# A change to a kernel

A Trainium2 kernel in raw Bass. Each change is traced through the code before it is run; then its result is given, and at the end why.

## The inputs

From the reference program:

~~~python
D_MODEL = 1024
BATCH = 1
SEQ = 256
DEPTH = 2
MEM_LEN = 256
CONV_DIM = 512
CONV_WIDTH = 3
MLA_HEADS = 8
QK_NOPE_DIM = 64
QK_ROPE_DIM = 32
V_HEAD_DIM = 64
Q_RANK = 384
KV_RANK = 256
ROPE_BASE = 10000.0
Q_BLOCK = 128
XATTN_HEADS = 4
XATTN_HEAD_DIM = D_MODEL // XATTN_HEADS
N_EXPERTS = 64
TOP_K = 8
N_GROUPS = 8
TOPK_GROUPS = 4
EXPERT_DIM = 256
SHARED_DIM = 256
ROUTE_SCALE = 2.5
LN_EPS = 1e-5
RMS_EPS = 1e-6
DEEPNORM_ALPHA = (2 * DEPTH) ** 0.25
DEEPNORM_BETA = (8 * DEPTH) ** -0.25
IN_SPLIT_SIZES = (CONV_DIM, CONV_DIM, CONV_DIM, Q_RANK, KV_RANK, QK_ROPE_DIM, D_MODEL, D_MODEL)
IN_DIM = 3 * CONV_DIM + Q_RANK + KV_RANK + QK_ROPE_DIM + 2 * D_MODEL
kernel_name = 'hybrid_conv_mla_memxattn_moe_deepnorm'
~~~

The reference program's inputs, by name, type and shape:

~~~text
x: float32 [1, 256, 1024]
mem: float32 [1, 256, 1024]
positions: int32 [1, 256]
w_in: float32 [2, 1024, 4256]
w_conv: float32 [2, 3, 1, 512]
w_conv_out: float32 [2, 512, 1024]
q_norm: float32 [2, 384]
w_uq: float32 [2, 384, 768]
kv_norm: float32 [2, 256]
w_uk: float32 [2, 256, 512]
w_uv: float32 [2, 256, 512]
w_attn_out: float32 [2, 512, 1024]
w_mix_out: float32 [2, 1024, 1024]
ln1_g: float32 [2, 1024]
ln1_b: float32 [2, 1024]
w_xq: float32 [2, 1024, 1024]
w_xk: float32 [2, 1024, 1024]
w_xv: float32 [2, 1024, 1024]
w_xo: float32 [2, 1024, 1024]
ln2_g: float32 [2, 1024]
ln2_b: float32 [2, 1024]
w_router: float32 [2, 1024, 64]
router_bias: float32 [2, 64]
w_gate: float32 [2, 64, 1024, 256]
w_up: float32 [2, 64, 1024, 256]
w_down: float32 [2, 64, 256, 1024]
ws_gate: float32 [2, 1024, 256]
ws_up: float32 [2, 1024, 256]
ws_down: float32 [2, 256, 1024]
ln3_g: float32 [2, 1024]
ln3_b: float32 [2, 1024]
~~~

## The kernel

This version passes the check below. Parts that the changes do not touch are left out, as marked.

~~~python
from contextlib import ExitStack
import numpy as np
import concourse.bass as bass
from concourse import mybir
ALU = mybir.AluOpType
ACT = mybir.ActivationFunctionType
AX_X = mybir.AxisListType.X
F32 = mybir.dt.float32
F32R = mybir.dt.float32r
I32 = mybir.dt.int32
P = 128
D_MODEL = 1024
SEQ = 256
DEPTH = 2
MEM_LEN = 256
# ... lines 16 to 19 left out
ROPE = 32
HALF_ROPE = ROPE // 2
QK = NOPE + ROPE
V_DIM = 64
# ... lines 24 to 27 left out
X_DIM = D_MODEL // X_HEADS
EXPERTS = 64
TOP_K = 8
GROUPS = 8
TOP_GROUPS = 4
EXPERT_DIM = 256
# ... lines 34 to 39 left out
TT = SEQ // P
KC = D_MODEL // P
# ... lines 42 to 51 stand in the diff
IN_B, IN_C, IN_H = 0, CONV_DIM, 2 * CONV_DIM
IN_Q = 3 * CONV_DIM
# ... lines 54 to 56 left out
STAGES = [
# ... lines 58 to 62 left out
WORK = 4
# ... lines 64 to 67 left out
JOBS = dict(STAGES)
SETUP_USES = 1
BANK_USES = [len(range(b, n_jobs, WORK)) for b in range(WORK)]
def job(stage, i=0):
    assert i < JOBS[stage]
    n = FIRST_JOB[stage] + i
    return n % WORK, SETUP_USES + n // WORK + 1
LOADS = ["cq", "ckv_uv", "c", "h", "b", "uq_uk", "ga0", "ga1", "gb0", "gb1", "conv_out", "attn_out",
         "mix0", "mix1", "xk0", "xk1", "xq0", "xq1", "xv0", "xv1", "xo0", "xo1", "shared", "down_router"]
DENSE_USES = len(LOADS) // RING
# ... lines 78 to 86 left out
def build_trunk(nc, x, mem, positions, w_in, w_conv, w_conv_out, q_norm, w_uq, kv_norm, w_uk, w_uv,
                w_attn_out, w_mix_out, ln1_g, ln1_b, w_xq, w_xk, w_xv, w_xo, ln2_g, ln2_b,
                w_router, router_bias, w_gate, w_up, w_down, ws_gate, ws_up, ws_down, ln3_g, ln3_b, out):
    with ExitStack() as ctx:
        def sb(name, shape, dt=F32):
            return ctx.enter_context(nc.sbuf_tensor(name, shape, dt))
        def sem(name):
# ... lines 94 to 105 stand in the diff
        iota = sb("iota", [P, SLOTS])
        par_all = sb("par_all", [P, DEPTH, N_PAR])
        par = sb("par", [P, N_PAR])
        cos = sb("cos", [P, TT, HALF_ROPE])
        sin = sb("sin", [P, TT, HALF_ROPE])
# ... lines 111 to 116 stand in the diff
            if len(shape) == 2:
                return v.rearrange("p (a b) -> p a b", a=shape[0])
            if len(shape) == 3:
                return v.rearrange("p (a b c) -> p a b c", a=shape[0], b=shape[1])
            return v
        K = 1024
# ... lines 123 to 136 left out
        S = view(6 * K, HEADS, 3 * P)
# ... lines 138 to 146 left out
        xV = view(4 * K, TT, D_MODEL)
        xqT = view(6 * K, KC, SEQ)
        xS = view(8 * K, X_HEADS, TT * MEM_LEN)
# ... lines 150 to 199 stand in the diff
        x_loaded = sem("x_loaded")
        mem_loaded = sem("mem_loaded")
# ... lines 202 to 208 left out
        slot_loaded = [sem(f"slot_loaded{s}") for s in range(RING)]
        ahead_loaded = sem("ahead_loaded")
        filled = [sem(f"filled{b}") for b in range(WORK)]
        taken = [sem(f"taken{b}") for b in range(WORK)]
# ... lines 213 to 218 stand in the diff
        max_ready = sem("max_ready")
# ... lines 220 to 228 left out
        ln_applied = sem("ln_applied")
# ... lines 230 to 232 left out
        chosen_ready = sem("chosen_ready")
# ... lines 234 to 244 stand in the diff
        gather_ready = [sem("gather_ready_a"), sem("gather_ready_b")]
# ... lines 246 to 251 stand in the diff
            eng.wait_ge(s, value)
            eng.sem_inc(passed, 1)
        def ordered(eng, s):
            n, last = [0], [None]
            def step(ins):
                n[0] += 1
                last[0] = (s, n[0])
                return ins.then_inc(s, 1)
# ... lines 260 to 262 left out
            def take(ins, l, stage, i=0):
                b, k = job(stage, i)
                return tell(ins, taken[b], l * BANK_USES[b] + k)
            def settle():
                if last[0]:
                    eng.wait_ge(*last[0])
# ... lines 269 to 274 left out
        def wait_filled(eng, l, stage, i=0):
            b, n = job(stage, i)
            eng.wait_ge(filled[b], l * BANK_USES[b] + n)
            return work[b]
        def wait_taken(eng, l, stage, count=None, first=0):
            last = {}
            for i in range(first, JOBS[stage] if count is None else first + count):
                b, n = job(stage, i)
                last[b] = n
            for b, n in last.items():
# ... lines 285 to 290 stand in the diff
            x2, m2 = x.rearrange("o s d -> (o s) d"), mem.rearrange("o s d -> (o s) d")
            sp.dma_start(mem_sb, m2.rearrange("(t p) d -> p t d", p=P)).then_inc(mem_loaded, 16)
            sp.dma_start(X[:, :, :], x2.rearrange("(t p) d -> p t d", p=P)).then_inc(x_loaded, 16)
            sp.wait_ge(small_loaded, SMALL_LOADS * 16)
            sp.wait_ge(consts_ready, 1)
# ... lines 296 to 356 left out
            more, start = sp.alloc_register("sp_rounds"), sp.alloc_register("sp_start")
            with sp.Fori(0, DEPTH) as l:
                base = sp.value_load(bodies[0:1, bass.ds(l, 1)], min_val=0, max_val=4 * BODIES * DEPTH)
# ... lines 360 to 366 stand in the diff
                        load_ln(l, ln1_g, ln1_b, 0)
                    for dst, src in sources(name, l, s):
                        sp.dma_start(dst, src).then_inc(slot_loaded[s], 16)
                load_ln(l, ln2_g, ln2_b, 1)
                def load_gate_up(dst, expert, loaded):
                    at = bass.ds(expert, 1)
                    for h, w in enumerate((e_gate, e_up)):
                        sp.dma_start(dst[:, h * SLOT // 2:(h + 1) * SLOT // 2].rearrange("p (k n) -> p k n", k=KC),
                                     w[at].rearrange("o p k f -> (o p) k f")).then_inc(loaded, 16)
                def load_down(s, pair_first):
                    for e in range(2):
                        sp.dma_start(chunks(s, 2, D_MODEL, e * SLOT // 2),
                                     e_down[bass.ds(pair_first + e, 1)].rearrange("o p k d -> (o p) k d")
                                     ).then_inc(slot_loaded[s], 16)
                first = sp.snap(l * EXPERTS)
                for e in range(2):
# ... lines 383 to 397 stand in the diff
                load_down(5, first + 2)
                def load_pair(l, i, j, pairs, gate_up=True):
# ... lines 400 to 417 stand in the diff
                    alone(sp, routing_ready, l + 1)
                    sp.reg_load(more, rounds[0:1, bass.ds(l, 1)])
                load_ln(l, ln3_g, ln3_b, 2)
            out_tiles = out.rearrange("o (t p) d -> p (o t) d", p=P)
            sp.wait_ge(layer_done, DEPTH)
            sp.dma_start(out_tiles[:, 0, :], X[:, 0, :]).then_inc(out_stored, 16)
            sp.wait_ge(ln_applied, 3 * DEPTH + 1)
            sp.dma_start(out_tiles[:, 1, :], X[:, 1, :]).then_inc(out_stored, 16)
            sp.wait_ge(out_stored, 32)
        @block.gpsimd
        def _(pool):
            step, tell, take, settle, restart = ordered(pool, pool_order)
# ... lines 430 to 462 left out
            with pool.Fori(0, DEPTH) as l:
# ... lines 464 to 466 left out
                for which in range(3):
# ... lines 468 to 478 left out
                    for half in range(2):
                        pool.wait_ge(norm_ready[half], l * 6 + 2 * which + 4)
                    pool.wait_ge(ln_loaded, (l * 3 + which + 1) * 32)
# ... lines 482 to 484 left out
                    for t in range(TT):
                        ins = pool.tensor_tensor(X[:, t, :], X[:, t, :], gb[:, 1, :], ALU.add)
                        if t == 0:
# ... lines 488 to 493 stand in the diff
            seen = {}
# ... lines 495 to 512 left out
            def wait_load(uses, name):
                n = LOADS.index(name)
                pe.wait_ge(slot_loaded[n % RING], (uses + (n // RING + 1)) * 32)
                return n % RING
            def accumulate(dst, pairs, l=None, arriving=None):
                for k, (a, b) in enumerate(pairs):
                    if arriving and k % 2 == 0:
                        bank, n = job(arriving, k // 2)
                        if n > seen.get(bank, -1):
                            pe.wait_ge(taken[bank], l * BANK_USES[bank] + n)
# ... lines 523 to 530 stand in the diff
                for c in range(2):
# ... lines 532 to 534 left out
                mm.then_inc(filled[b], 1)
# ... lines 536 to 553 left out
            def by_feature(l, stage, i, src, weights, at=0, arriving=None):
                w = open_job(l, stage, i)
                k = weights.shape[1]
                for m in range(2):
                    cols = slice(at + m * P, at + (m + 1) * P)
# ... lines 559 to 561 left out
                return mm
# ... lines 563 to 569 stand in the diff
                    by_token(l, "cq", t, t, XT, chunks(s, KC, Q_RANK), Q_RANK, arriving="xT0")
                s = wait_load(uses, "ckv_uv")
                for t in range(TT):
                    by_token(l, "ckv", t, t, XT, chunks(s, KC, KV_RANK + ROPE), KV_RANK + ROPE)
                for name in ("c", "h", "b"):
                    s = wait_load(uses, name)
# ... lines 576 to 705 left out
                for t in range(TT):
                    for half in range(2):
                        for c in range(2):
                            mm = pe.matmul(moe_sum[2 * t + half][:, :], sharedT[:, c, t * P:(t + 1) * P],
# ... lines 710 to 796 stand in the diff
                with pe.Fori(0, more) as r:
                    with pe.Fori(start, BODIES) as i:
                        expert_body(pe.snap(base + r * BODIES + i))
                    pe.reg_mov(start, 0)
# ... lines 801 to 809 stand in the diff
            act.dma_start(pos_i[:, :], positions.rearrange("o (t p) -> p (o t)", p=P),
# ... lines 811 to 838 left out
            with act.Fori(0, DEPTH) as l:
# ... lines 840 to 904 left out
                for h in range(X_HEADS):
                    act.wait_ge(xmax_ready, l * X_HEADS + (h + 1))
                    w = wait_filled(act, l, "xscores", h)
                    for t in range(TT):
                        cols = slice(t * MEM_LEN, (t + 1) * MEM_LEN)
# ... lines 910 to 924 left out
                take(act.activation(score, w[:, 0:TT * P].rearrange("p (t e) -> p t e", t=TT)[:, :, 0:EXPERTS], ACT.Sigmoid),
                     l, "router")
# ... lines 927 to 958 stand in the diff
                restart()
        @block.vector
        def _(dve):
            step, tell, take, settle, restart = ordered(dve, dve_order)
            def then(ins):
                step(ins)
                settle()
# ... lines 966 to 972 left out
            for t in range(TT):
                for half in range(2):
                    cols = slice(half * BANK, (half + 1) * BANK)
# ... lines 976 to 997 left out
            def add_and_normalize(l, stage, which):
                dve.wait_ge(ln_applied, l * 3 + which + 1)
                for i in range(4):
# ... lines 1001 to 1003 left out
                    ins = dve.scalar_tensor_tensor(out=X[:, t, cols], in0=X[:, t, cols], scalar=ALPHA, in1=w[:, :],
# ... lines 1005 to 1049 left out
            with dve.Fori(0, DEPTH) as l:
# ... lines 1051 to 1186 left out
                    take(dve.tensor_copy(xpT[:, h, :, :], w[:, :].rearrange("p (m t) -> p m t", m=2)), l, "xpT", h)
# ... lines 1188 to 1231 left out
                then(dve.tensor_tensor(weight, score, chosen, ALU.mult))
# ... lines 1233 to 1254 stand in the diff
                then(dve.tensor_copy(bodies_f[:, 0:1], bodies[:, bass.ds(l, 1)]))
# ... lines 1256 to 1303 stand in the diff
        "w_attn_out", "w_mix_out", "ln1_g", "ln1_b", "w_xq", "w_xk", "w_xv", "w_xo", "ln2_g", "ln2_b",
# ... lines 1305 to 1320 left out
~~~

## The check

Each version is built for the chip and then run in the instruction-level simulator with its race detector on. The run must end, and the outputs must be finite and agree with the reference within bounds. A version can fail by a data race, a semaphore race, a deadlock, NaN or inf, wrong values, a read of memory that it has not written, or a refusal by the build. The simulator fills memory that was never written with NaN and refuses most reads of bytes that still belong to an earlier tile. The race detector takes semaphore waits and drains, with what follows from them, as order. Queue order serves between TensorE's matmuls and transposes, except in the row-tile case below; on another engine it does not order a compute instruction's write after an earlier compute instruction's read, whatever the distance. It also counts as data races, when nothing orders them, two engines on one PSUM bank and 32-partition quadrant, reads included; two matmuls from different row tiles of one tiling mode into one bank and quadrant; and two Pool instructions in which different Q7 cores both read or both write the same 16 partitions, the cores being counted from each operand's start partition. A wait on an engine's compute instruction covers its earlier compute instructions. Most reads of SBUF or PSUM bytes last written under another tensor's name are refused, padding included.

## Change 1, to the kernel above

~~~diff
--- before.py
+++ after.py
@@ -42,10 +42,13 @@
 BANK = 512
 SLOT = KC * BANK
 RING = 6
-SLOTS = 64
+SLOTS = 32
 PAIRS = EXPERTS // 2
-BODIES = PAIRS // 2
-PADDED = EXPERTS + 4
+BATCH = 4
+BODY_PAIRS = 2 * BATCH
+BODIES = PAIRS // BODY_PAIRS
+RING_USES = BODY_PAIRS // 2
+PADDED = EXPERTS + 2 * BATCH
 MASKED = -1e30
 FAR = 1e4
 TAKEN = 3e30
@@ -94,12 +97,11 @@
             return ctx.enter_context(nc.semaphore(name))
         ring = sb("ring", [P, RING, SLOT])
         X = sb("X", [P, TT, D_MODEL])
-        XT = sb("XT", [P, KC, SEQ])
         memT = sb("memT", [P, KC, MEM_LEN])
-        arena = sb("arena", [P, 18 * 1024])
-        out_hi = sb("out_hi", [P, D_MODEL], F32R)
-        out_lo = sb("out_lo", [P, D_MODEL], F32R)
-        selT = sb("selT", [P, 2, SEQ], F32R)
+        pos = sb("pos", [P, PADDED, TT])
+        gates = sb("gates", [P, PADDED, TT])
+        gated = sb("gated", [P, BATCH, P])
+        slot_gate = sb("slot_gate", [P, 2, BATCH])
         ident = sb("ident", [P, P])
         earlier = sb("earlier", [P, P])
         mask = sb("mask", [P, 3 * P])
@@ -111,6 +113,36 @@
         small = sb("small", [P, 96])
         rounds = sb("rounds", [1, DEPTH], I32)
         bodies = sb("bodies", [1, DEPTH + 1], I32)
+        pos_i = sb("pos_i", [P, TT], I32)
+        pos_f = small[:, 0:2]
+        sumsq = small[:, 2:6]
+        rstd = small[:, 6:10]
+        row_max = small[:, 10:26].rearrange("p (h t) -> p h t", t=TT)
+        row_sum = small[:, 26:42].rearrange("p (h t) -> p h t", t=TT)
+        moments = small[:, 54:58]
+        ln_rstd = small[:, 90:92]
+        ln_shift = small[:, 92:94]
+        group_score = small[:, 58:74]
+        group_rank = small[:, 74:90]
+        top8 = sb("top8", [P, TT, 8])
+        gate_sum = sb("gate_sum", [P, TT])
+        busiest = sb("busiest", [P, 4])
+        bodies_f = sb("bodies_f", [1, 2])
+        penalty = sb("penalty", [P, TT * GROUPS])
+        stats = sb("stats", [P, TT, 12])
+        minus_half = sb("minus_half", [P, 1])
+        inv_freq = sb("inv_freq", [P, HALF_ROPE])
+        with nc.sbuf_tensor("XT", [P, KC, SEQ], F32) as XT, nc.sbuf_tensor("arena", [P, 18 * 1024], F32) as arena:
+            pass
+        sel = sb("sel", [P, BATCH, 2, TT, SLOTS], F32R)
+        sel_gate = sb("sel_gate", [P, BATCH, 2, TT, SLOTS])
+        selT = sb("selT", [P, 2, BATCH, P], F32R)
+        sb("below_out", [P, 10 * 1024])
+        out_hi = sb("out_hi", [P, D_MODEL], F32R)
+        out_lo = sb("out_lo", [P, D_MODEL], F32R)
+        sb("below_x", [P, 2 * 1024])
+        x_lo = sb("x_lo", [P, TT, D_MODEL], F32R)
+        x_hi = sb("x_hi", [P, TT, D_MODEL], F32R)
         def view(at, *shape):
             n = int(np.prod(shape))
             v = arena[:, at:at + n]
@@ -150,50 +182,26 @@
         xpT = view(10 * K, X_HEADS, 2, SEQ)
         xoT = view(12 * K, KC, SEQ)
         centred = view(2 * K, TT, D_MODEL)
-        xg = [view(2 * K + b * K, KC, P) for b in range(2)]
-        sel = [view(4 * K + b * 256, TT, P) for b in range(2)]
-        act_gate = view(5 * K - 512, EXPERT_DIM)
-        hid = view(5 * K - 256, EXPERT_DIM)
-        hidT = view(5 * K, 2, P)
-        sharedT = view(5 * K + 256, 2, SEQ)
-        shared_act = view(6 * K, 2, SEQ)
-        score = view(6 * K + 512, TT, EXPERTS)
-        biased = view(6 * K + 640, TT, EXPERTS)
-        masked = view(6 * K + 768, TT, EXPERTS)
-        marked = view(6 * K + 896, TT, EXPERTS)
-        chosen = view(7 * K, TT, EXPERTS)
-        weight = view(7 * K + 128, TT, EXPERTS)
-        gates = view(7 * K + 256, TT, PADDED)
-        pos = view(7 * K + 256 + 2 * PADDED, TT, PADDED)
-        top2 = view(7 * K + 768, TT * GROUPS, 8)
-        cmp_a = view(8 * K, TT * GROUPS, GROUPS)
-        cmp_b = view(8 * K + 128, TT * GROUPS, GROUPS)
-        before_group = view(8 * K + 256, GROUPS, GROUPS)
-        ones = view(8 * K + 640, P)
-        gpair = [view(8 * K + 768 + 4 * b, TT, 2) for b in range(2)]
-        ahead = view(9 * K, 2, SLOT)
+        sharedT = view(2 * K, 2, SEQ)
+        shared_act = view(2 * K + 512, 2, SEQ)
+        score = view(3 * K, TT, EXPERTS)
+        biased = view(3 * K + 128, TT, EXPERTS)
+        masked = view(3 * K + 256, TT, EXPERTS)
+        marked = view(3 * K + 384, TT, EXPERTS)
+        chosen = view(3 * K + 512, TT, EXPERTS)
+        weight = view(3 * K + 640, TT, EXPERTS)
+        top2 = view(3 * K + 768, TT * GROUPS, 8)
+        cmp_a = view(3 * K + 896, TT * GROUPS, GROUPS)
+        cmp_b = view(4 * K, TT * GROUPS, GROUPS)
+        before_group = view(4 * K + 128, GROUPS, GROUPS)
+        ones = view(4 * K + 256, P)
+        xg = [view(2 * K + b * 4 * K, KC, BATCH * P) for b in range(2)]
+        ahead = view(6 * K, 2, SLOT)
+        act_gate = view(12 * K, EXPERT_DIM)
+        hid = view(12 * K + 256, EXPERT_DIM)
+        hidT = view(12 * K + 512, 2, P)
         mem_sb = view(0, TT, D_MODEL)
         ang = view(2 * K, 8, TT * HALF_ROPE)
-        pos_i = sb("pos_i", [P, TT], I32)
-        pos_f = small[:, 0:2]
-        sumsq = small[:, 2:6]
-        rstd = small[:, 6:10]
-        row_max = small[:, 10:26].rearrange("p (h t) -> p h t", t=TT)
-        row_sum = small[:, 26:42].rearrange("p (h t) -> p h t", t=TT)
-        moments = small[:, 54:58]
-        ln_rstd = small[:, 90:92]
-        ln_shift = small[:, 92:94]
-        group_score = small[:, 58:74]
-        group_rank = small[:, 74:90]
-        top8 = sb("top8", [P, TT, 8])
-        gate_sum = sb("gate_sum", [P, TT])
-        slot_gate = sb("slot_gate", [P, 2])
-        busiest = sb("busiest", [P, 4])
-        bodies_f = sb("bodies_f", [1, 2])
-        penalty = sb("penalty", [P, TT * GROUPS])
-        stats = sb("stats", [P, TT, 12])
-        minus_half = sb("minus_half", [P, 1])
-        inv_freq = sb("inv_freq", [P, HALF_ROPE])
         work = [ctx.enter_context(nc.psum_tensor(f"work{b}", [P, BANK], F32)) for b in range(WORK)]
         moe_sum = [ctx.enter_context(nc.psum_tensor(f"moe_sum{b}", [P, BANK], F32)) for b in range(4)]
         passed = sem("passed")
@@ -213,6 +221,8 @@
         act_order = sem("act_order")
         dve_order = sem("dve_order")
         pool_order = sem("pool_order")
+        x_hi_ready = sem("x_hi_ready")
+        x_split_ready = sem("x_split_ready")
         squares_ready = sem("squares_ready")
         qk_ready = sem("qk_ready")
         conv_ready = sem("conv_ready")
@@ -234,11 +244,14 @@
         routing_ready = sem("routing_ready")
         shared_down = sem("shared_down")
         sel_ready = sem("sel_ready")
+        sel_gate_ready = sem("sel_gate_ready")
         gate_up_done = sem("gate_up_done")
         silu_ready = sem("silu_ready")
         hid_ready = sem("hid_ready")
-        selT_filled = sem("selT_filled")
+        gated_filled = sem("gated_filled")
+        gated_ready = sem("gated_ready")
         selT_ready = sem("selT_ready")
+        slot_gate_ready = sem("slot_gate_ready")
         hidT_filled = sem("hidT_filled")
         hidT_ready = sem("hidT_ready")
         gather_filled = [sem("gather_filled_a"), sem("gather_filled_b")]
@@ -246,6 +259,7 @@
         down_filled = [sem("down_filled_0"), sem("down_filled_1")]
         hi_ready = [sem("hi_ready_0"), sem("hi_ready_1")]
         lo_ready = [sem("lo_ready_0"), sem("lo_ready_1")]
+        straight_done = sem("straight_done")
         scattered = sem("scattered")
         out_stored = sem("out_stored")
         def alone(eng, s, value):
@@ -285,6 +299,10 @@
                 eng.wait_ge(taken[b], l * BANK_USES[b] + n)
         def chunks(slot, k, n, at=0):
             return ring[:, slot, at:at + k * n].rearrange("p (k n) -> p k n", k=k)
+        def in_chunks(x, t):
+            return x[:, t, :].rearrange("p (q c) -> p c q", c=KC)
+        def by_chunk(x, t):
+            return x[:, t, :].rearrange("p (c q) -> p c q", c=KC)
         block = ctx.enter_context(nc.Block())
         @block.sync
         def _(sp):
@@ -360,7 +378,7 @@
                 for n, name in enumerate(LOADS):
                     s = n % RING
                     if n < RING:
-                        alone(sp, down_filled[1] if s % 3 == 2 else gate_up_done, base * 2 + 1)
+                        alone(sp, down_filled[1] if s % 3 == 2 else gate_up_done, base * BODY_PAIRS + (1 + s // 3))
                     else:
                         wait_read(l, n - RING)
                     if name == "xq1":
@@ -383,15 +401,14 @@
                     wait_read(l, len(LOADS) - RING + e)
                     sp.sem_inc(slot_loaded[e], 32)
                     load_gate_up(ring[:, e, :], first + (4 + e), slot_loaded[e])
+                b, n = job("xpT", JOBS["xpT"] - 1)
+                alone(sp, filled[b], l * BANK_USES[b] + n)
+                load_gate_up(ahead[:, 0, :], first, ahead_loaded)
                 wait_read(l, len(LOADS) - RING + 2)
                 load_down(2, first)
                 wait_read(l, len(LOADS) - RING + 3)
+                load_gate_up(ahead[:, 1, :], first + 1, ahead_loaded)
                 load_gate_up(ring[:, 3, :], first + 2, slot_loaded[3])
-                b, n = job("xT2", JOBS["xT2"] - 1)
-                alone(sp, filled[b], l * BANK_USES[b] + n)
-                alone(sp, ln_applied, l * 3 + 3)
-                for e in range(2):
-                    load_gate_up(ahead[:, e, :], first + e, ahead_loaded)
                 wait_read(l, len(LOADS) - RING + 4)
                 load_gate_up(ring[:, 4, :], first + 3, slot_loaded[4])
                 wait_read(l, len(LOADS) - RING + 5)
@@ -400,18 +417,18 @@
                     pair_first = sp.snap(l * EXPERTS + i * 4 + 2 * j)
                     for e in range(2):
                         if gate_up:
-                            sp.wait_ge(gate_up_done, pairs + j)
+                            sp.wait_ge(gate_up_done, pairs + (j + 1))
                             load_gate_up(ring[:, 3 * j + e, :], pair_first + e, slot_loaded[3 * j + e])
-                    sp.wait_ge(down_filled[1], pairs + j)
+                    sp.wait_ge(down_filled[1], pairs + (j + 1))
                     load_down(3 * j + 2, pair_first)
-                pairs = sp.snap((base + 1) * 2)
+                pairs = sp.snap(base * BODY_PAIRS + 2)
                 load_pair(l, 1, 0, pairs, gate_up=False)
                 load_pair(l, 1, 1, pairs)
                 sp.reg_mov(more, 1)
                 sp.reg_mov(start, 2)
                 with sp.Fori(0, more) as r:
-                    with sp.Fori(start, BODIES) as i:
-                        pairs = sp.snap((base + r * BODIES + i) * 2)
+                    with sp.Fori(start, PAIRS // 2) as i:
+                        pairs = sp.snap((base + r * BODIES) * BODY_PAIRS + i * 2)
                         for j in range(2):
                             load_pair(l, i, j, pairs)
                     sp.reg_mov(start, 0)
@@ -488,6 +505,11 @@
                             step(ins)
                         else:
                             ins.then_inc(ln_applied, 1)
+                    if which == 1:
+                        for t in range(TT):
+                            pool.wait_ge(x_hi_ready, l * TT + (t + 1))
+                            pool.tensor_tensor(by_chunk(x_lo, t), in_chunks(X, t), by_chunk(x_hi, t).bitcast(F32),
+                                               ALU.subtract).then_inc(x_split_ready, 1)
                 restart()
         @block.tensor
         def _(pe):
@@ -523,8 +545,8 @@
                             seen[bank] = n
                     mm = pe.matmul(dst, a, b, start=(k == 0), stop=(k == len(pairs) - 1))
                 return mm
-            pe.sem_inc(gate_up_done, 1)
-            pe.sem_inc(down_filled[1], 1)
+            pe.sem_inc(gate_up_done, 2)
+            pe.sem_inc(down_filled[1], 2)
             pe.wait_ge(ident_ready, 1)
             pe.wait_ge(mem_loaded, 16)
             for b in range(WORK):
@@ -563,7 +585,7 @@
             more, start = pe.alloc_register("pe_rounds"), pe.alloc_register("pe_start")
             with pe.Fori(0, DEPTH) as l:
                 base = pe.value_load(bodies[0:1, bass.ds(l, 1)], min_val=0, max_val=4 * BODIES * DEPTH)
-                uses = pe.snap(base + l * DENSE_USES)
+                uses = pe.snap(base * RING_USES + l * DENSE_USES)
                 transpose_norm(l, "xT0", 0)
                 s = wait_load(uses, "cq")
                 for t in range(TT):
@@ -710,87 +732,106 @@
                                       w_down_sb[:, c, half * BANK:(half + 1) * BANK],
                                       start=(c == 0), stop=False, skip_group_check=True)
                 mm.then_inc(shared_down, 1)
-                def transpose_sel(b, gathers, first=False):
-                    pe.wait_ge(sel_ready, gathers + l)
-                    if not first:
-                        pe.wait_ge(gather_ready[1], gathers - 1)
+                def gather(c, bank):
+                    dst = work[bank][:, :].rearrange("p (k t s) -> p k t s", t=TT, s=SLOTS)
                     for t in range(TT):
-                        pe.transpose(work[3][:, t * P:(t + 1) * P], sel[b][:, t, :], ident[:, :])
-                    for t in range(TT):
-                        mm = pe.matmul(work[3][:, SEQ:SEQ + 2], sel[b][:, t, :], gpair[b][:, t, :],
-                                       start=(t == 0), stop=(t == TT - 1))
-                    mm.then_inc(selT_filled, 1)
-                def gather(b, half):
-                    w = work[0] if half == 0 else work[3]
-                    for c in range(4):
-                        for t in range(TT):
-                            mm = pe.matmul(w[:, c * P:(c + 1) * P], X[:, t, 4 * half + c::KC], sel[b][:, t, :],
-                                           start=(t == 0), stop=(t == TT - 1))
-                    mm.then_inc(gather_filled[half], 1)
+                        src = sel[:, :, :, t, :].rearrange("p k e s -> p (k e) s")
+                        for part in (x_hi, x_lo):
+                            mm = pe.matmul(dst[:, :, t, :], part[:, t, c * P:(c + 1) * P], src,
+                                           start=(part is x_hi), stop=(part is x_lo))
+                    mm.then_inc(gather_filled[c % 2], 1)
+                def transpose_gated():
+                    for k in range(BATCH):
+                        mm = pe.transpose(work[0][:, k * P:(k + 1) * P],
+                                          sel_gate[:, k, :, :, :].rearrange("p e t s -> p (e t s)"), ident[:, :])
+                    mm.then_inc(gated_filled, 1)
                 for b in range(WORK):
                     last = SETUP_USES + max(n for n in range(n_jobs) if n % WORK == b) // WORK + 1
                     if last > seen.get(b, -1):
                         pe.wait_ge(taken[b], l * BANK_USES[b] + last)
                         seen[b] = last
-                pe.wait_ge(ln_applied, l * 3 + 3)
                 before = pe.snap(base * 2 + l)
-                transpose_sel(0, before + 1, first=True)
-                gather(0, 0)
-                pe.wait_ge(selT_ready, before + 1)
-                gather(0, 1)
-                def scatter(b, pair):
+                pe.wait_ge(x_split_ready, l * TT + TT)
+                pe.wait_ge(sel_ready, before + 1)
+                for c in range(KC):
+                    if c >= 2:
+                        pe.wait_ge(gather_ready[c % 2], before * (KC // 2) + c // 2)
+                    gather(c, (3, 1)[c % 2])
+                    if c == 1:
+                        pe.wait_ge(sel_gate_ready, before + 1)
+                        transpose_gated()
+                pe.wait_ge(gated_ready, before + 1)
+                def scatter(b, k, order):
+                    for part in (out_hi, out_lo):
+                        for q, half in order:
+                            rows = slice(q * SLOTS, (q + 1) * SLOTS)
+                            mm = pe.matmul(moe_sum[2 * (q % TT) + half][:, :], selT[rows, b, k, :],
+                                           part[rows, half * BANK:(half + 1) * BANK],
+                                           start=False, stop=False, skip_group_check=True)
+                    return mm
+                def scatter_straight(b, k, pairs):
                     for half in range(2):
-                        pe.wait_ge(hi_ready[half], pair)
-                        pe.wait_ge(lo_ready[half], pair)
-                        cols = slice(half * BANK, (half + 1) * BANK)
-                        for t in range(TT):
-                            for part in (out_hi, out_lo):
-                                mm = pe.matmul(moe_sum[2 * t + half][:, :], selT[:, b, t * P:(t + 1) * P],
-                                               part[:, cols], start=False, stop=False, skip_group_check=True)
-                    mm.then_inc(scattered, 1)
+                        pe.wait_ge(hi_ready[half], pairs)
+                        pe.wait_ge(lo_ready[half], pairs)
+                    scatter(b, k, ((0, 0), (1, 0), (2, 1), (3, 1))).then_inc(straight_done, 1)
+                def scatter_crossed(b, k, pairs):
+                    pe.wait_ge(straight_done, pairs)
+                    scatter(b, k, ((2, 0), (3, 0), (0, 1), (1, 1))).then_inc(scattered, 1)
                 def expert_body(body, first=False):
-                    loaded = pe.snap((body + (l + 1) * DENSE_USES) * 32)
-                    pairs = pe.snap(body * 2)
-                    gathers = pe.snap(pairs + l)
-                    for j in range(2):
-                        pe.wait_ge(gather_ready[0], gathers + (j + 1))
-                        if first and j == 0:
+                    loaded = pe.snap((body * RING_USES + (l + 1) * DENSE_USES) * 32)
+                    pairs = pe.snap(body * BODY_PAIRS)
+                    batch = pe.snap(body * 2 + l)
+                    for q in range(BODY_PAIRS):
+                        b, k, slot = q // BATCH, q % BATCH, 3 * (q % 2)
+                        arrived = 32 * (q // 2 + 1)
+                        if first and q == 0:
                             pe.wait_ge(ahead_loaded, l * 64 + 64)
                         else:
                             for e in range(2):
-                                pe.wait_ge(slot_loaded[3 * j + e], loaded + 32)
+                                pe.wait_ge(slot_loaded[slot + e], loaded + arrived)
+                        if k == 3:
+                            pe.wait_ge(gated_ready, batch + (b + 2))
                         for c in range(KC):
-                            if c == KC // 2:
-                                pe.wait_ge(gather_ready[1], gathers + (j + 1))
+                            if k == 0:
+                                pe.wait_ge(gather_ready[c % 2], (batch + b) * (KC // 2) + (c // 2 + 1))
                             for e in range(2):
-                                src = ahead if first and j == 0 else ring[:, 3 * j:3 * j + 2, :]
+                                src = ahead if first and q == 0 else ring[:, slot:slot + 2, :]
                                 wgu = src[:, e, :].rearrange("p (w k n) -> p w k n", w=2, k=KC)
-                                mm = pe.matmul(work[0][e * SLOTS:(e + 1) * SLOTS, :],
-                                               xg[j][:, c, e * SLOTS:(e + 1) * SLOTS], wgu[:, :, c, :],
-                                               start=(c == 0), stop=(c == KC - 1))
+                                rows = slice(e * TT * SLOTS, (e + 1) * TT * SLOTS)
+                                mm = pe.matmul(work[0][rows, :],
+                                               xg[b][:, c, k * P + e * TT * SLOTS:k * P + (e + 1) * TT * SLOTS],
+                                               wgu[:, :, c, :], start=(c == 0), stop=(c == KC - 1))
                         mm.then_inc(gate_up_done, 1)
-                        if not (first and j == 0):
-                            scatter(1 - j, pairs + j)
-                        transpose_sel(1 - j, gathers + (j + 2))
-                        pe.wait_ge(hid_ready, pairs + (j + 1))
+                        if not (first and q == 0):
+                            if k == 1:
+                                pe.wait_ge(selT_ready, batch + (b + 1))
+                            scatter_straight((b - (k == 0)) % 2, (k - 1) % BATCH, pairs + q)
+                        if k == 0:
+                            pe.wait_ge(sel_ready, batch + (b + 2))
+                        pe.wait_ge(gather_ready[1], (batch + (b + 1)) * (KC // 2) + k)
+                        gather(2 * k, 3)
+                        pe.wait_ge(hid_ready, pairs + (q + 1))
                         for c in range(2):
-                            mm = pe.transpose(work[1][:, c * P:(c + 1) * P], hid[:, c * P:(c + 1) * P], ident[:, :])
+                            mm = pe.transpose(work[0][:, c * P:(c + 1) * P], hid[:, c * P:(c + 1) * P], ident[:, :])
                         mm.then_inc(hidT_filled, 1)
-                        gather(1 - j, 0)
-                        pe.wait_ge(hidT_ready, pairs + (j + 1))
-                        pe.wait_ge(slot_loaded[3 * j + 2], loaded + 32)
+                        if not (first and q == 0):
+                            scatter_crossed((b - (k == 0)) % 2, (k - 1) % BATCH, pairs + q)
+                        pe.wait_ge(hidT_ready, pairs + (q + 1))
+                        pe.wait_ge(slot_loaded[slot + 2], loaded + arrived)
                         for half in range(2):
-                            w = work[2 - half]
+                            w = work[1 + half]
                             for c in range(2):
                                 for e in range(2):
-                                    wd = chunks(3 * j + 2, 2, D_MODEL, e * SLOT // 2)
-                                    mm = pe.matmul(w[e * SLOTS:(e + 1) * SLOTS, :],
-                                                   hidT[:, c, e * SLOTS:(e + 1) * SLOTS],
-                                                   wd[:, c, half * BANK:(half + 1) * BANK],
+                                    rows = slice(e * TT * SLOTS, (e + 1) * TT * SLOTS)
+                                    wd = chunks(slot + 2, 2, D_MODEL, e * SLOT // 2)
+                                    mm = pe.matmul(w[rows, :], hidT[:, c, rows], wd[:, c, half * BANK:(half + 1) * BANK],
                                                    start=(c == 0), stop=(c == 1))
                             mm.then_inc(down_filled[half], 1)
-                        pe.wait_ge(selT_ready, gathers + (j + 2))
-                        gather(1 - j, 1)
+                        if k == 2:
+                            pe.wait_ge(sel_gate_ready, batch + (b + 2))
+                            transpose_gated()
+                        pe.wait_ge(gather_ready[0], (batch + (b + 1)) * (KC // 2) + (k + 1))
+                        gather(2 * k + 1, 3)
                 expert_body(base, first=True)
                 pe.reg_mov(more, 1)
                 pe.reg_mov(start, 1)
@@ -801,9 +842,10 @@
                     alone(pe, routing_ready, l + 1)
                     pe.reg_load(more, rounds[0:1, bass.ds(l, 1)])
                 done = pe.value_load(bodies[0:1, bass.ds(l + 1, 1)], min_val=0, max_val=4 * BODIES * DEPTH)
-                scatter(1, done * 2)
+                scatter_straight(1, BATCH - 1, done * BODY_PAIRS)
+                scatter_crossed(1, BATCH - 1, done * BODY_PAIRS)
                 for half in range(2):
-                    pe.wait_ge(gather_ready[half], done * 2 + (l + 1))
+                    pe.wait_ge(gather_ready[half], (done * 2 + (l + 1)) * (KC // 2))
         @block.scalar
         def _(act):
             step, tell, take, settle, restart = ordered(act, act_order)
@@ -927,32 +969,36 @@
                 w = wait_filled(act, l, "shared", 0)
                 take(act.activation(shared_act, w[:, :].rearrange("p (m t) -> p m t", m=2), ACT.Silu),
                      l, "shared", 0)
-                def take_sel(b, gathers):
-                    act.wait_ge(selT_filled, gathers)
-                    act.copy(selT[:, b, :], work[3][:, 0:SEQ])
-                    act.copy(slot_gate[0:SLOTS, b:b + 1], work[3][0:SLOTS, SEQ:SEQ + 1])
-                    act.copy(slot_gate[SLOTS:P, b:b + 1], work[3][SLOTS:P, SEQ + 1:SEQ + 2]).then_inc(selT_ready, 1)
-                def take_gather(b, gathers):
-                    act.wait_ge(gather_filled[0], gathers)
-                    act.copy(xg[b][:, 0:4, :], work[0][:, :].rearrange("p (c s) -> p c s", c=4)
-                             ).then_inc(gather_ready[0], 1)
+                act.wait_ge(ln_applied, l * 3 + 3)
+                for t in range(TT):
+                    act.copy(by_chunk(x_hi, t), in_chunks(X, t)).then_inc(x_hi_ready, 1)
+                def take_gather(b, c, bank, count):
+                    act.wait_ge(gather_filled[0], count)
+                    act.copy(xg[b][:, c, :], work[bank][:, :]).then_inc(gather_ready[0], 1)
+                def take_gated(count):
+                    act.wait_ge(gated_filled, count)
+                    act.copy(gated[:, :, :], work[0][:, :].rearrange("p (k t) -> p k t", k=BATCH)).then_inc(gated_ready, 1)
                 before = act.snap(base * 2 + l)
-                take_sel(0, before + 1)
-                take_gather(0, before + 1)
+                for c in range(0, KC, 2):
+                    take_gather(0, c, 3, before * (KC // 2) + (c // 2 + 1))
+                    if c == 0:
+                        take_gated(before + 1)
                 act.reg_mov(more, 1)
                 with act.Fori(0, more) as r:
                     with act.Fori(0, BODIES) as i:
-                        pairs = act.snap((base + r * BODIES + i) * 2)
-                        gathers = act.snap(pairs + l)
-                        for j in range(2):
-                            act.wait_ge(gate_up_done, pairs + (j + 2))
+                        pairs = act.snap((base + r * BODIES + i) * BODY_PAIRS)
+                        batch = act.snap((base + r * BODIES + i) * 2 + l)
+                        for q in range(BODY_PAIRS):
+                            b, k = q // BATCH, q % BATCH
+                            act.wait_ge(gate_up_done, pairs + (q + 3))
                             act.activation(act_gate, work[0][:, 0:EXPERT_DIM], ACT.Silu).then_inc(silu_ready, 1)
-                            take_sel(1 - j, gathers + (j + 2))
-                            take_gather(1 - j, gathers + (j + 2))
+                            take_gather(1 - b, 2 * k, 3, (batch + (b + 1)) * (KC // 2) + (k + 1))
                             for half in range(2):
-                                act.wait_ge(down_filled[half], pairs + (j + 1 + half))
-                                act.copy(out_hi[:, half * BANK:(half + 1) * BANK], work[2 - half][:, :]
+                                act.wait_ge(down_filled[half], pairs + (q + 1 + 2 * half))
+                                act.copy(out_hi[:, half * BANK:(half + 1) * BANK], work[1 + half][:, :]
                                          ).then_inc(hi_ready[half], 1)
+                            if k == 2:
+                                take_gated(batch + (b + 2))
                     alone(act, routing_ready, l + 1)
                     act.reg_load(more, rounds[0:1, bass.ds(l, 1)])
                 normalize(l, 2)
@@ -1233,22 +1279,20 @@
                 then(dve.tensor_reduce(gate_sum[:, :], weight, AX_X, ALU.add))
                 then(dve.reciprocal(gate_sum[:, :], gate_sum[:, :]))
                 then(dve.tensor_scalar(gate_sum[:, :], gate_sum[:, :], ROUTE_SCALE, None, ALU.mult))
-                then(dve.tensor_tensor(gates[:, :, 0:EXPERTS], weight,
+                gates_t = gates[:, :, :].rearrange("p e t -> p t e")
+                pos_t = pos[:, :, :].rearrange("p e t -> p t e")
+                then(dve.tensor_tensor(gates_t[:, :, 0:EXPERTS], weight,
                                        gate_sum[:, :].unsqueeze(2).to_broadcast([P, TT, EXPERTS]), ALU.mult))
-                step(dve.tensor_copy(gates[:, :, EXPERTS:PADDED], gates[:, :, 0:4]))
+                step(dve.tensor_copy(gates[:, EXPERTS:PADDED, :], gates[:, 0:2 * BATCH, :]))
                 w = wait_filled(dve, l, "place")
-                then(dve.tensor_scalar(pos[:, :, 0:EXPERTS], chosen, -FAR, FAR, ALU.mult, ALU.add))
-                step(dve.tensor_tensor(pos[:, :, 0:EXPERTS], pos[:, :, 0:EXPERTS],
-                                       w[:, 0:2 * EXPERTS].rearrange("p (t e) -> p t e", t=TT), ALU.add))
-                then(dve.tensor_copy(marked, w[:, 2 * EXPERTS:4 * EXPERTS].rearrange("p (t e) -> p t e", t=TT)))
-                take(dve.tensor_tensor(weight[:, 0, :], marked[:, 0, :], w[:, 3 * EXPERTS:4 * EXPERTS], ALU.add), l, "place")
+                then(dve.tensor_scalar(pos_t[:, :, 0:EXPERTS], chosen, -FAR, FAR, ALU.mult, ALU.add))
+                step(dve.tensor_tensor(pos_t[:, :, 0:EXPERTS], pos_t[:, :, 0:EXPERTS],
+                                       w[:, 0:TT * EXPERTS].rearrange("p (t e) -> p t e", t=TT), ALU.add))
+                take(dve.tensor_reduce(busiest[:, 0:1], w[:, TT * EXPERTS:2 * TT * EXPERTS], AX_X, ALU.max), l, "place")
                 settle()
-                step(dve.tensor_tensor(pos[:, 1, 0:EXPERTS], pos[:, 1, 0:EXPERTS], marked[:, 0, :], ALU.add))
-                step(dve.tensor_reduce(busiest[:, 0:1], weight[:, 0, :], AX_X, ALU.max))
-                settle()
-                step(dve.tensor_scalar(pos[:, :, EXPERTS:PADDED], pos[:, :, 0:4], -float(SLOTS), None, ALU.add))
+                step(dve.tensor_scalar(pos[:, EXPERTS:PADDED, :], pos[:, 0:2 * BATCH, :], -float(SLOTS), None, ALU.add))
                 then(dve.tensor_scalar(busiest[:, 1:2], busiest[:, 0:1], float(SLOTS), 1.0, ALU.is_gt, ALU.add))
-                for n in range(2, SEQ // SLOTS):
+                for n in range(2, P // SLOTS):
                     then(dve.tensor_scalar(busiest[:, 2:3], busiest[:, 0:1], float(n * SLOTS), None, ALU.is_gt))
                     then(dve.tensor_tensor(busiest[:, 1:2], busiest[:, 1:2], busiest[:, 2:3], ALU.add))
                 step(dve.tensor_copy(rounds[:, bass.ds(l, 1)], busiest[0:1, 1:2]))
@@ -1256,48 +1300,71 @@
                 then(dve.scalar_tensor_tensor(out=bodies_f[:, 1:2], in0=busiest[0:1, 1:2], scalar=float(BODIES),
                                               in1=bodies_f[:, 0:1], op0=ALU.mult, op1=ALU.add))
                 tell(dve.tensor_copy(bodies[:, bass.ds(l + 1, 1)], bodies_f[:, 1:2]), routing_ready, l + 1)
-                def build_sel(b, first):
+                def build_sel(first):
                     dve.tensor_tensor(
-                        sel[b].rearrange("p t (e s) -> p t e s", e=2),
-                        pos[:, :, first].unsqueeze(3).to_broadcast([P, TT, 2, SLOTS]),
-                        iota[:, :].unsqueeze(1).unsqueeze(1).to_broadcast([P, TT, 2, SLOTS]), ALU.is_equal)
-                    dve.tensor_copy(gpair[b], gates[:, :, first]).then_inc(sel_ready, 1)
-                def take_gather(b, gathers):
-                    dve.wait_ge(gather_filled[1], gathers)
-                    dve.tensor_copy(xg[b][:, 4:8, :], work[3][:, :].rearrange("p (c s) -> p c s", c=4)
-                                    ).then_inc(gather_ready[1], 1)
+                        sel[:, :, :, :, :].rearrange("p k e t s -> p (k e t) s"),
+                        pos[:, first, :].rearrange("p e t -> p (e t)").unsqueeze(2).to_broadcast([P, 2 * BATCH * TT, SLOTS]),
+                        iota[:, :].unsqueeze(1).to_broadcast([P, 2 * BATCH * TT, SLOTS]), ALU.is_equal
+                    ).then_inc(sel_ready, 1)
+                def build_gated(first, count):
+                    dve.wait_ge(sel_ready, count)
+                    dve.tensor_tensor(
+                        sel_gate[:, :, :, :, :].rearrange("p k e t s -> p (k e t) s"),
+                        sel[:, :, :, :, :].rearrange("p k e t s -> p (k e t) s").bitcast(F32),
+                        gates[:, first, :].rearrange("p e t -> p (e t)").unsqueeze(2).to_broadcast([P, 2 * BATCH * TT, SLOTS]),
+                        ALU.mult).then_inc(sel_gate_ready, 1)
+                def take_gated(b, count):
+                    dve.wait_ge(gated_ready, count)
+                    dve.tensor_scalar(selT[:, b, :, :], gated[:, :, :], 0.0, None, ALU.is_gt).then_inc(selT_ready, 1)
+                    dve.tensor_reduce(slot_gate[:, b, :], gated[:, :, :], AX_X, ALU.add).then_inc(slot_gate_ready, 1)
+                def take_gather(b, c, bank, count):
+                    dve.wait_ge(gather_filled[1], count)
+                    dve.tensor_copy(xg[b][:, c, :], work[bank][:, :]).then_inc(gather_ready[1], 1)
                 settle()
-                for j in range(2):
-                    build_sel(j, slice(2 * j, 2 * j + 2))
-                take_gather(0, base * 2 + (l + 1))
+                before = dve.snap(base * 2 + l)
+                build_sel(slice(0, 2 * BATCH))
+                build_gated(slice(0, 2 * BATCH), before + 1)
+                for c in range(1, KC, 2):
+                    take_gather(0, c, 1, before * (KC // 2) + (c // 2 + 1))
+                    if c == 1:
+                        take_gated(0, before + 1)
                 restart()
                 dve.reg_mov(more, 1)
                 with dve.Fori(0, more) as r:
                     with dve.Fori(0, BODIES) as i:
-                        pairs = dve.snap((base + r * BODIES + i) * 2)
-                        gathers = dve.snap(pairs + l)
-                        for j in range(2):
-                            dve.wait_ge(silu_ready, pairs + (j + 1))
-                            dve.scalar_tensor_tensor(out=hid, in0=act_gate, scalar=slot_gate[:, j:j + 1],
+                        pairs = dve.snap((base + r * BODIES + i) * BODY_PAIRS)
+                        batch = dve.snap((base + r * BODIES + i) * 2 + l)
+                        for q in range(BODY_PAIRS):
+                            b, k = q // BATCH, q % BATCH
+                            upcoming = bass.ds(i * (4 * BATCH) + (b + 1) * 2 * BATCH, 2 * BATCH)
+                            if k == 0:
+                                dve.wait_ge(gather_filled[1], (batch + (b + 1)) * (KC // 2))
+                                build_sel(upcoming)
+                                dve.wait_ge(slot_gate_ready, batch + (b + 1))
+                            dve.wait_ge(silu_ready, pairs + (q + 1))
+                            dve.scalar_tensor_tensor(out=hid, in0=act_gate, scalar=slot_gate[:, b, k:k + 1],
                                                      in1=work[0][:, EXPERT_DIM:2 * EXPERT_DIM],
                                                      op0=ALU.mult, op1=ALU.mult).then_inc(hid_ready, 1)
-                            dve.wait_ge(hidT_filled, pairs + (j + 1))
-                            dve.tensor_copy(hidT, work[1][:, 0:2 * P].rearrange("p (c s) -> p c s", c=2)
+                            dve.wait_ge(hidT_filled, pairs + (q + 1))
+                            dve.tensor_copy(hidT, work[0][:, 0:2 * P].rearrange("p (c s) -> p c s", c=2)
                                             ).then_inc(hidT_ready, 1)
-                            build_sel(j, bass.ds(i * 4 + (2 * j + 4), 2))
+                            if k == 1:
+                                build_gated(upcoming, batch + (b + 2))
                             for half in range(2):
                                 cols = slice(half * BANK, (half + 1) * BANK)
-                                dve.wait_ge(hi_ready[half], pairs + (j + 1))
-                                dve.tensor_tensor(out_lo[:, cols], work[2 - half][:, :], out_hi[:, cols].bitcast(F32),
+                                dve.wait_ge(hi_ready[half], pairs + (q + 1))
+                                dve.tensor_tensor(out_lo[:, cols], work[1 + half][:, :], out_hi[:, cols].bitcast(F32),
                                                   ALU.subtract).then_inc(lo_ready[half], 1)
-                            take_gather(1 - j, gathers + (j + 2))
-                    dve.wait_ge(sel_ready, (base + (r + 1) * BODIES) * 2 + (l * 2 + 2))
-                    then(dve.tensor_scalar(pos, pos, -float(SLOTS), None, ALU.add))
+                            take_gather(1 - b, 2 * k + 1, 3, (batch + (b + 1)) * (KC // 2) + (k + 1))
+                            if k == 2:
+                                take_gated(1 - b, batch + (b + 2))
+                    dve.wait_ge(sel_gate_ready, (base + (r + 1) * BODIES) * 2 + (l + 1))
+                    then(dve.tensor_scalar(pos[:, :, :], pos[:, :, :], -float(SLOTS), None, ALU.add))
                     restart()
                     alone(dve, routing_ready, l + 1)
                     dve.reg_load(more, rounds[0:1, bass.ds(l, 1)])
                 done = dve.value_load(bodies[0:1, bass.ds(l + 1, 1)], min_val=0, max_val=4 * BODIES * DEPTH)
-                dve.wait_ge(scattered, done * 2)
+                dve.wait_ge(scattered, done * BODY_PAIRS)
                 add_and_normalize(l, None, 2)
                 restart()
 _INS = ["x", "mem", "positions", "w_in", "w_conv", "w_conv_out", "q_norm", "w_uq", "kv_norm", "w_uk", "w_uv",
~~~

### Trace

1. Hunks in order.
- Constants: SLOTS 32, BATCH 4, BODY_PAIRS 8, BODIES 4, RING_USES 4, PADDED 72.
- Allocation: `XT` and `arena` are opened and closed, and `sel`, `sel_gate`, `selT`, `out_hi`, `out_lo`, `x_lo`, `x_hi` are laid over them. Views move.
- Semaphores: x_hi/x_split, sel_gate, gated, slot_gate and straight_done are added.
- SP: release counts, order of the `ahead` loads, loop over PAIRS // 2.
- Pool: `x_lo`. PE: gather, gated transposes, two scatters, body of eight pairs.
- ACT: `x_hi`, gather and gated copies. DVE: per-tile places, selections, gate sums.

2. Space. Over XT (2048 floats): sel 4*2*2*32 = 512, sel_gate 512, selT 1024, exactly 2048. Over arena: below_out 0–10K, out_hi 10–11K, out_lo 11–12K, below_x 12–14K, x_lo 14–16K, x_hi 16–18K, the same end. About 10 KiB of separate tensors went and about 3.2 KiB came, so the total shrinks.

3. Do live views collide? xg[0] is 2–6K, xg[1] 6–10K, ahead 6–14K, act_gate/hid/hidT 12K to 12K+768. So `ahead` covers xg[1], out_hi, out_lo and act_gate. It is read only in the first pair. ACT writes act_gate after `gate_up_done, pairs + (q + 3)`: 2 initial plus 1, so that pair's matmuls have ended. xg[1] waits on gather_filled and out_hi on down_filled, both after those matmuls. Separate.

4. Are `ahead` loads too early? ahead[0] (6–10K) covers xqT and xS; SP waits for the last xpT transposes, which read xS. ahead[1] (10–14K) covers xpT and xoT; it follows `wait_read(l, 21)`, and LOADS[21] is xo1, the last reader of xoT. The removed ln_applied wait guarded score and its neighbours, now at 2–5K. The body of wait_read is left out but keeps its role.

5. xg[0] over sharedT, score and ones: its writers wait for a gather; the gather waits for `sel_ready`, issued after all DVE routing, and PE read sharedT and the place operands earlier. Where ones and before_group are written each layer is left out.

6. Names. PE reads sel, selT, out_hi and x_hi under the names that wrote them, in full. The next layer's XT is written after PE's xT0. Is the unused final selT write before it? PE ends on `gather_ready[half], (done*2+l+1)*4`; for half 1 that is DVE's k=3 copy, after the k=2 selT write. Covered.

7. x split. ACT waits ln_applied l*3+3, then writes x_hi[c*128+q] = X[8q+c], the same features as the old stride-KC slice. Pool waits x_hi_ready l*2+t+1, so X is complete; PE waits x_split_ready l*2+2. Later X writers follow PE through scattered.

8. Gather. The moving operand is 8 groups of 32 = 256 columns per tile t; dst is `(k t s)`, 512 columns, one bank. The second t starts again with start=True: this clears bits, not data, as the Trainium skill's PSUM page says, and t=0's columns are finished. Initial: even c in bank 3 to ACT, odd in bank 1 to DVE; c=2 waits for before*4+1. Body: the even gather waits for gather_ready[1] at (batch+b+1)*4+k, the odd for gather_ready[0] at +k+1. Bank 3 alternates correctly.

9. Bank 0 carries gate/up, hidT and gated transposes. hidT waits for hid_ready, behind both readers; gated transposes come after hidT_ready; at k=3 the gate/up waits for gated_ready batch+b+2. Banks 1 and 2: scatter_straight waits for hi and lo of the previous pair before the next down product.

10. Scatter uses row tiles of 32. Could two row tiles meet in one bank? Straight: q0→bank 0, q1→2, q2→1, q3→3. Crossed: q2→0, q3→2, q0→1, q1→3. Each call has four distinct banks. Crossed waits straight_done. The next straight waits hi_ready, which follows down_filled issued after crossed. So all pairs are ordered. Start partitions 0/32/64/96 are those the skill's TensorE page lists.

11. Ring counts. Slot 0 at a layer's start waits base*8+1: 2 initial plus pair base*8-2, its last user. load_pair(1,0) waits base*8+3, pair 0's down; i=2, j=0 waits base*8+5, pair 2. Second round, i=0: base*8+33, pair 30, right for pair 32. Loads: 4 uses per body per slot, `arrived` 32..128; slots 0,1 receive 32 by sem_inc for the pair read from ahead.

12. Selection reuse. At k=0 DVE waits gather_filled[1] (batch+b+1)*4 before overwriting sel. Its own earlier read by build_gated is covered, as PE took sel_gate_ready before the later gathers. sel_gate is rewritten at k=1 after hidT_filled, behind the previous transposes. ACT's gated write follows PE's wait on the new sel_gate_ready, behind DVE's previous reads. selT[1-b] is rewritten at k=2, after the k=0 crossed scatter. slot_gate's own-engine reads return through hid_ready and hidT_filled; its read waits slot_gate_ready.

13. Cycle test at b=0: k=0 build_sel needs only the completed previous gathers; PE's sel_ready batch+2 follows. k=1 build_gated feeds PE at k=2, ACT copies, DVE takes it, PE waits at the next k=1. Last body, b=1: k=3's gather copies end the round; the bodies ahead read columns 64–71. No cycle.

14. Values. Places are per tile, so the cross-tile offset goes; busiest takes the maximum of both tile totals and adds for >32, >64, >96, at most 4 rounds. Columns 64–71 are experts 0–7 minus 32, the next round. pos is lowered after sel_gate_ready (base+(r+1)*4)*2+l+1, the exact count. Row q = 2e+t adds to tile q%2. Gates sum over one token per slot; is_gt gives ones for positive gates.

15. Operands: Pool touches only SBUF; one PSUM input per DVE instruction; transposes fp32. Hidden users of changed constants cannot be seen.

16. Every printed hazard closes. The riskiest access is the row-tiled scatter, closed by `pe.wait_ge(straight_done, pairs)` and the hi_ready chain; next is ahead under xg[1] and out_hi, closed by gather_filled and down_filled. Residual doubt is the overlay's treatment at build and the hidden writes of ones and before_group. A pass is forecast.

Verdict before the run: it passes the check (chance of passing: 75 in 100).

### Result

The version passed the check. It also gave the right result on a Trainium2 chip.

## Why change 1 passed

A near version failed with a data race:

~~~text
PsumBankConflict: PSUM bank conflict (core 0): PE WRITE(moe_sum0) and the earlier PE WRITE(moe_sum0) both use PSUM bank 4, partitions 0-31, and nothing orders them: the earlier instruction is PE instruction #919 and engine PE is only synchronized with PE instructions through #898. PSUM collision: two Tensor Engine matmuls from different row tiles (stationary operands at SBUF partitions 0 and 64, tiling mode 32x128) write the same PSUM bank quadrant (partitions 0-127 and 0-127) without ordering. The PE array runs different row tiles of one tiling mode concurrently; on trn2 this is NRT error 1004 (PSUM_COLLISION) at 4 or more fp32 columns per matmul and silently wrong sums at 1-2 columns.
[cut]
~~~

From that version to this one:

~~~diff
--- before.py
+++ after.py
@@ -260,4 +260,5 @@
         hi_ready = [sem("hi_ready_0"), sem("hi_ready_1")]
         lo_ready = [sem("lo_ready_0"), sem("lo_ready_1")]
+        straight_done = sem("straight_done")
         scattered = sem("scattered")
         out_stored = sem("out_stored")
@@ -761,12 +762,6 @@
                         transpose_gated()
                 pe.wait_ge(gated_ready, before + 1)
-                def scatter(b, k, pairs):
-                    for half in range(2):
-                        pe.wait_ge(hi_ready[half], pairs)
-                        pe.wait_ge(lo_ready[half], pairs)
-                    straight = ((0, 0), (1, 0), (2, 1), (3, 1))
-                    crossed = ((2, 0), (0, 1), (3, 0), (1, 1))
-                    back = ((0, 0), (2, 1), (1, 0), (3, 1))
-                    for part, order in ((out_hi, straight), (out_hi, crossed), (out_lo, crossed), (out_lo, back)):
+                def scatter(b, k, order):
+                    for part in (out_hi, out_lo):
                         for q, half in order:
                             rows = slice(q * SLOTS, (q + 1) * SLOTS)
@@ -774,5 +769,13 @@
                                            part[rows, half * BANK:(half + 1) * BANK],
                                            start=False, stop=False, skip_group_check=True)
-                    mm.then_inc(scattered, 1)
+                    return mm
+                def scatter_straight(b, k, pairs):
+                    for half in range(2):
+                        pe.wait_ge(hi_ready[half], pairs)
+                        pe.wait_ge(lo_ready[half], pairs)
+                    scatter(b, k, ((0, 0), (1, 0), (2, 1), (3, 1))).then_inc(straight_done, 1)
+                def scatter_crossed(b, k, pairs):
+                    pe.wait_ge(straight_done, pairs)
+                    scatter(b, k, ((2, 0), (3, 0), (0, 1), (1, 1))).then_inc(scattered, 1)
                 def expert_body(body, first=False):
                     loaded = pe.snap((body * RING_USES + (l + 1) * DENSE_USES) * 32)
@@ -803,13 +806,15 @@
                             if k == 1:
                                 pe.wait_ge(selT_ready, batch + (b + 1))
-                            scatter((b - (k == 0)) % 2, (k - 1) % BATCH, pairs + q)
+                            scatter_straight((b - (k == 0)) % 2, (k - 1) % BATCH, pairs + q)
+                        if k == 0:
+                            pe.wait_ge(sel_ready, batch + (b + 2))
+                        pe.wait_ge(gather_ready[1], (batch + (b + 1)) * (KC // 2) + k)
+                        gather(2 * k, 3)
                         pe.wait_ge(hid_ready, pairs + (q + 1))
                         for c in range(2):
                             mm = pe.transpose(work[0][:, c * P:(c + 1) * P], hid[:, c * P:(c + 1) * P], ident[:, :])
                         mm.then_inc(hidT_filled, 1)
-                        if k == 0:
-                            pe.wait_ge(sel_ready, batch + (b + 2))
-                        pe.wait_ge(gather_ready[1], (batch + (b + 1)) * (KC // 2) + k)
-                        gather(2 * k, 3)
+                        if not (first and q == 0):
+                            scatter_crossed((b - (k == 0)) % 2, (k - 1) % BATCH, pairs + q)
                         pe.wait_ge(hidT_ready, pairs + (q + 1))
                         pe.wait_ge(slot_loaded[slot + 2], loaded + arrived)
@@ -838,5 +843,6 @@
                     pe.reg_load(more, rounds[0:1, bass.ds(l, 1)])
                 done = pe.value_load(bodies[0:1, bass.ds(l + 1, 1)], min_val=0, max_val=4 * BODIES * DEPTH)
-                scatter(1, BATCH - 1, done * BODY_PAIRS)
+                scatter_straight(1, BATCH - 1, done * BODY_PAIRS)
+                scatter_crossed(1, BATCH - 1, done * BODY_PAIRS)
                 for half in range(2):
                     pe.wait_ge(gather_ready[half], (done * 2 + (l + 1)) * (KC // 2))
~~~

The place most likely to break is the scatter. With `SLOTS` 32, each matmul takes `selT[rows, b, k, :]` from 32 partitions, so q = 0..3 are four row tiles, and q and q+2 add into the same `moe_sum[2 * (q % TT) + half]`. The deciding rule is in the PSUM skill page and the message: matmuls from different row tiles of one tiling mode into one bank and quadrant need ordering, and queue order does not give it.

Here the straight half uses banks 0, 2, 1, 3 for q0..q3, for both `out_hi` and `out_lo`, so each bank keeps one row tile. The crossed half brings the other row tile to each bank only after `pe.wait_ge(straight_done, pairs)`. The next straight half stands behind `hi_ready`, whose `down_filled` matmuls are issued after the crossed ones.

The near version issued straight, crossed, crossed, back in one call, with no wait between them. Its message names moe_sum0 written from partitions 0 and 64: q0 and q2 at half 0, the entries `(0, 0)` and `(2, 0)`. PE was synchronized only through #898, while the earlier write was #919. Which of its order changes gave that pair (straight to crossed, or crossed to back) is likely the first; the message does not say.

The trace in hindsight. The forecast was right. Step 10 decided it: four distinct banks per half, `straight_done` between halves, `hi_ready` before the next straight. Step 12's ground "PE took sel_gate_ready before the later gathers" is true. In the body the wait on sel_gate_ready stands at k=2, after `gather(0, 3)` and `gather(2, 3)` but before `gather(6, 3)` and `gather(7, 3)`; DVE's wait for (batch+b+1)*4 covers gather 7, so the conclusion holds. Step 4 has one false ground: the removed ln_applied wait did not guard score and its neighbours. The old `ahead` was `view(9 * K, 2, SLOT)`, and score through gpair all lay below 9K, so its loads never touched them; it reached into XN, at 16–18K, and the new one, at 6–14K, does not, so the conclusion holds. The other recounts agree: 2048 floats over XT, base*8+1, base*8+33, four rounds. Steps 4 and 5 lean on left-out bodies (`wait_read`, the writers of ones and before_group). The pass settles the doubts about the overlay at build and those hidden writes for this input; the chip run gave the right result too.

To carry over. When a change shrinks a matmul's contraction to 32-partition row tiles that accumulate into shared PSUM banks, list the bank of each row tile in issue order and look for a wait or an explicit drain wherever a bank passes from one row tile to another.
